# A change to a kernel

A Trainium2 kernel in raw Bass. Each change is traced through the code before it is run; then its result is given, and at the end why.

## The inputs

From the reference program:

~~~python
D_MODEL = 2048
BATCH = 1
SEQ = 256
DEPTH = 2
N_MIXERS = 2
N_MLA_LAYERS = (DEPTH + 1) // 2
N_SB_LAYERS = DEPTH // 2
MLA_HEADS = 16
Q_LORA_RANK = 512
KV_LORA_RANK = 512
QK_NOPE_DIM = 128
QK_ROPE_DIM = 64
V_HEAD_DIM = 128
ROPE_THETA = 10000.0
SB_HEADS = 16
SB_HEAD_DIM = 128
D_FF = ((8 * D_MODEL + 3 * 256 - 1) // (3 * 256)) * 256
Q_BLOCK = 128
RMS_EPS = 1e-6
kernel_name = "hybrid_mla_stickbreaking_trunk"
_drawn_inputs = setup_inputs
def setup_inputs(seed: int = 0) -> dict:
    key = jax.random.key(seed)
    ks = jax.random.split(key, 16)
    def dense(k, shape):
        return jax.random.normal(k, shape, jnp.float32) * (shape[-2] ** -0.5)
    def gain(k, shape):
        return 1.0 + 0.02 * jax.random.normal(k, shape, jnp.float32)
    x = jax.random.normal(ks[0], (BATCH, SEQ, D_MODEL), jnp.float32)
    positions = jnp.broadcast_to(jnp.arange(SEQ, dtype=jnp.int32), (BATCH, SEQ))
    return {
        "x": x,
        "positions": positions,
        "attn_norm": gain(ks[1], (DEPTH, D_MODEL)),
        "mla_w_in": dense(ks[2], (N_MLA_LAYERS, D_MODEL, Q_LORA_RANK + KV_LORA_RANK + QK_ROPE_DIM)),
        "mla_q_norm": gain(ks[3], (N_MLA_LAYERS, Q_LORA_RANK)),
        "mla_kv_norm": gain(ks[4], (N_MLA_LAYERS, KV_LORA_RANK)),
        "mla_w_uq": dense(ks[5], (N_MLA_LAYERS, Q_LORA_RANK, MLA_HEADS * (QK_NOPE_DIM + QK_ROPE_DIM))),
        "mla_w_ukv": dense(ks[6], (N_MLA_LAYERS, KV_LORA_RANK, MLA_HEADS * (QK_NOPE_DIM + V_HEAD_DIM))),
        "mla_w_o": dense(ks[7], (N_MLA_LAYERS, MLA_HEADS * V_HEAD_DIM, D_MODEL)),
        "sb_w_in": dense(ks[8], (N_SB_LAYERS, D_MODEL, 3 * SB_HEADS * SB_HEAD_DIM)),
        "sb_w_o": dense(ks[9], (N_SB_LAYERS, SB_HEADS * SB_HEAD_DIM, D_MODEL)),
        "ffn_norm": gain(ks[10], (DEPTH, D_MODEL)),
        "ffn_w_gate_up": dense(ks[11], (DEPTH, D_MODEL, 2 * D_FF)),
        "ffn_w_down": dense(ks[12], (DEPTH, D_FF, D_MODEL)),
        "final_norm": gain(ks[13], (D_MODEL,)),
    }
def setup_inputs(seed=0):
    import zlib
    import numpy as np
    out = dict(_drawn_inputs(seed))
    spreads = {}
    factors = {'attn_norm': 3.774,
     'mla_q_norm': 8.0,
     'mla_kv_norm': 8.0,
     'ffn_norm': 2.836,
     'final_norm': 2.764}
    for name, (base, spread) in spreads.items():
        noise = np.random.default_rng([zlib.crc32(name.encode()), seed]).standard_normal(out[name].shape)
        drawn = base * np.exp(spread * noise) if base else spread * noise
        out[name] = __import__('jax').numpy.asarray(drawn.astype(out[name].dtype))
    for name, factor in factors.items():
        out[name] = (out[name] * factor).astype(out[name].dtype)
    return out
~~~

## The kernel

This version passes the check below. Parts that the changes do not touch are left out, as marked.

~~~python
from contextlib import ExitStack
import numpy as np
import concourse.bass as bass
from concourse import mybir
F32 = mybir.dt.float32
F32R = mybir.dt.float32r
BF16 = mybir.dt.bfloat16
I32 = mybir.dt.int32
ACT = mybir.ActivationFunctionType
ALU = mybir.AluOpType
AX_X = mybir.AxisListType.X
P = 128
M = 2
D = 2048
KD = D // P
LORA = 512
KL = LORA // P
NOPE, ROPE, VD = 128, 64, 128
HEADS, GH = 16, 4
# ... lines 20 to 22 left out
CW = 512
PAIRS = FF // CW
HW = 1024
RAW, CUT = 8, 4
LA = 3
EPS = 1e-6
MLA_SCALE = float(NOPE + ROPE) ** -0.5
SB_SCALE = float(128) ** -0.5
MASKED = -1e30
# ... lines 32 to 39 stand in the diff
        count, fills = 0, [0] * RAW
# ... lines 41 to 61 stand in the diff
        if j + LA < b.n:
# ... lines 63 to 65 left out
        k = self.bodies.index(b) + 1
        return (self.bodies[k], 0, j + LA - b.n) if k < len(self.bodies) else None
# ... lines 68 to 78 stand in the diff
        "sb0": Body("sb0", 24), "sb": Body("sb", 24, GROUPS - 1),
        "wo1a": Body("wo1a", 16), "wo1b": Body("wo1b", 16),
# ... lines 81 to 83 left out
    st = Stream(list(bodies.values()))
# ... lines 85 to 91 left out
    def src_mla(g):
        def src(it, j):
# ... lines 94 to 115 left out
    with ExitStack() as ctx:
# ... lines 117 to 121 left out
        def sb(name, shape, dt):
            off = (top[0] + 63) // 64 * 64
            top[0] = off + size(shape, dt)
            return at(name, shape, dt, off)
        def sem(name):
            return ctx.enter_context(nc.semaphore(name))
# ... lines 128 to 130 left out
        gfin = at("gfin", [P, D], F32, top[0] - size([P, KD, M * P], F32R))
        w_raw = sb("w_raw", [P, RAW, HW], F32)
        w_hi = sb("w_hi", [P, CUT, HW], F32R)
        w_lo = sb("w_lo", [P, CUT, HW], F32R)
# ... lines 135 to 163 left out
        sg = sb("sg", [P, M, CW], F32)
        hm = sb("hm", [P, M, CW], F32)
        junk = [t_[:, :, :].rearrange("p m c -> p (m c)").bitcast(BF16) for t_ in (sg, hm)]
# ... lines 167 to 172 left out
        NG = 4 * KD + 2 * KL
        gain_rows = sb("gain_rows", [NG, P], F32)
        gain = sb("gain", [P, NG], F32)
        pos_i = sb("pos_i", [P, M], I32)
        pos_f = sb("pos_f", [P, M], F32)
        inv_f = sb("inv_f", [P, ROPE // 2], F32)
        ang = sb("ang", [P, M, ROPE // 2], F32)
        turns = sb("turns", [P, M, ROPE // 2], F32)
        red_s = sb("red_s", [P, M, ROPE // 2], F32)
        red_c = sb("red_c", [P, M, ROPE // 2], F32)
        rope_c = sb("rope_c", [P, M, ROPE], F32)
        rope_s = sb("rope_s", [P, M, ROPE], F32)
        r_t1 = sb("r_t1", [P, M, GH, ROPE], F32)
        r_t2 = sb("r_t2", [P, M, GH, ROPE], F32)
        kr = sb("kr", [P, M, ROPE], F32)
# ... lines 188 to 193 stand in the diff
        nt = sb("nt", [P, M], F32)
        rstd = sb("rstd", [P, M], F32)
# ... lines 196 to 209 left out
        landed = [sem(f"w_landed{s}") for s in range(RAW)]
# ... lines 211 to 217 stand in the diff
        pool_step = sem("pool_step")
        gain_full = sem("gain_full")
        gain_done = sem("gain_done")
        acc_free = [[sem(f"acc{a}{m}_free") for m in range(M)] for a in range(2)]
        tp_full = [sem(f"tp{b}_full") for b in range(2)]
        tp_free = [sem(f"tp{b}_free") for b in range(2)]
        t_hi_done = sem("t_hi_done")
        ssq_done = sem("ssq_done")
        ms_done = sem("ms_done")
        ln_done = sem("ln_done")
        y0_done = sem("y0_done")
        rstd_done = sem("rstd_done")
        dve_step = sem("dve_step")
        rope_ready = sem("rope_ready")
        angles_done = sem("angles_done")
        sin_done = sem("sin_done")
        pos_landed = sem("pos_landed")
# ... lines 235 to 237 left out
        sb_scale_done = sem("sb_scale_done")
# ... lines 239 to 245 stand in the diff
        exp_done = sem("exp_done")
# ... lines 247 to 257 left out
        a_done = sem("a_masked")
# ... lines 259 to 272 stand in the diff
                    dst = w_raw[:, s, :].rearrange("p (t c) -> p t c", t=src.shape[1])
                    sp.dma_start(dst, src).then_inc(landed[s], 16)
            for b in st.bodies:
                if b.iters == 1:
                    load(b, 0)
# ... lines 278 to 285 stand in the diff
            pool.memset(ident_h[:, :], 0.0).then_inc(pool_step, 1)
# ... lines 287 to 302 left out
        ACC0 = {"win": 0, "mla": 2}
        ACC1 = {"win": 0, "mla": 1}
# ... lines 305 to 312 left out
        UH = KD // 4
        TP0 = {"win": 0, "lat": UH, "mla": UH + 3}
# ... lines 315 to 326 left out
        N_ATTN0, N_Q, N_KV, N_FFN0, N_ATTN1, N_FFN1, N_FINAL = range(7)
        @block.tensor
        def _(pe):
            def products(b, it, j, a, hi, lo, k0, nk, n, c0=0, first=False, last=False, free=None):
                if free is not None and not (isinstance(free, int) and free == 0):
# ... lines 332 to 339 stand in the diff
                        xh = hi[:, k0 + k, m * P:(m + 1) * P]
# ... lines 341 to 344 left out
                mm.then_inc(half_used, 1)
            def turn(b, before, tiles):
# ... lines 347 to 350 left out
                mm.then_inc(tp_full[b], 1)
# ... lines 352 to 363 stand in the diff
                             free=free if j == 0 else None)
# ... lines 365 to 429 left out
            def mla_group(b, it, g, before):
# ... lines 431 to 435 left out
                for j in range(3, 7):
                    a, k = (j - 3) // 2, (j - 3) % 2
                    if isinstance(g, int) and g == 0 and j == 3:
                        pe.wait_ge(tp_free[0], TP0["lat"] + 2)
                        pe.wait_ge(tp_free[1], TP1["lat"] + 2)
# ... lines 441 to 447 stand in the diff
                            pe.wait_ge(pv_free, heads0 + 2 * j + 2)
                    products(b, 0, j, j // 8, ot_hi, ot_lo, 2 * (j % 8), 2, CW, first=j % 8 == 0,
                             last=j % 8 == 7,
# ... lines 451 to 456 stand in the diff
                    products(b, it, j, j // 8, xt_hi, xt_lo, 2 * (j % 8), 2, CW, first=j % 8 == 0,
                             last=j % 8 == 7, free=c + (ACC0, ACC1)[j // 8][gu] if j % 8 == 0 else None)
# ... lines 459 to 462 left out
            def turn_pair(layer, c, u):
                if u == 0:
                    for m in range(M):
                        pe.wait_ge(acc_free[1][m], c + (ACC1[f"gu{layer}"] + 1))
                turn(u, c + (TP0, TP1)[u][f"pair{layer}"], tiles_of(hm, 2 * u))
# ... lines 468 to 476 stand in the diff
                             free=ACC1[gu] if j == 8 else None)
# ... lines 478 to 483 left out
                with pe.Fori(0, 2) as it:
                    for j in range(44):
                        a, k = j // 22, j % 22
                        if k == 20:
                            pe.wait_ge(tp_free[0], TP0[f"pair{layer}"] + PAIRS)
# ... lines 489 to 526 left out
            def sb_group(b, it, g, attention):
                a0, a1 = g * 2 + ACC0["sb"], g + ACC1["sb"]
                for j in range(24):
# ... lines 530 to 532 left out
                    attention(j)
# ... lines 534 to 540 stand in the diff
                products(b, 0, j, 1, xt_hi, xt_lo, 2 * (j % 8), 2, CW, first=j == 8, last=j == 15)
# ... lines 542 to 556 left out
            pe.wait_ge(tp_free[0], TP0["lat"] + 1)
            pe.wait_ge(tp_free[1], TP1["lat"] + 1)
            mla_group(bodies["mla0"], 0, 0, latents_and_kr)
# ... lines 560 to 570 stand in the diff
                c = j // 8
                products(b, 0, j, c % 2, xt_hi, xt_lo, 2 * (j % 8), 2, CW, first=j % 8 == 0,
                         last=j % 8 == 7, free=(0, ACC1["sb"], ACC0["sb"] + 1)[c] if j % 8 == 0 else None)
# ... lines 574 to 580 stand in the diff
            def cut(target):
# ... lines 582 to 591 stand in the diff
                    for j in range(b.n):
                        cut(st.ahead(b, 0, j))
                        side(b, 0, j)
                else:
                    with act.Fori(0, b.iters) as it:
                        for j in range(b.n):
                            cut(st.ahead(b, it, j))
                            side(b, it, j)
            def chunk_full(b, it, j):
                act.wait_ge(half_used, st.number(b, it, j) + 1)
            def turned_hi(u, count, thi, dst, gains):
                act.wait_ge(tp_full[u], count)
# ... lines 604 to 606 left out
                else:
                    act.activation(dst[:, 0, :], tp[u][:, 0:M * P], ACT.Copy, scale=gain[:, gains:gains + 1])
                    act.activation(dst[:, 1, :], tp[u][:, M * P:], ACT.Copy,
                                   scale=gain[:, gains + 1:gains + 2]).then_inc(t_hi_done, 1)
# ... lines 611 to 618 stand in the diff
                act.wait_ge(ms_done, norm + 1)
                if norm:
                    act.wait_ge(rstd_done, norm)
                act.activation(ln_ms[:, :], ms[:, :], ACT.Ln).then_inc(ln_done, 1)
                act.wait_ge(ln_done, norm + 1)
                act.activation(y0[:, :], ln_ms[:, :], ACT.Exp, scale=-0.5).then_inc(y0_done, 1)
# ... lines 625 to 638 stand in the diff
               .then_inc(small_landed, 16)
            act.dma_start(gain_rows[G_Q:G_Q + KL, :], mla_q_norm.rearrange("l (k p) -> (l k) p", p=P))\
# ... lines 641 to 651 stand in the diff
            act.wait_ge(gain_done, 1)
            turned_h("win", 0, G_ATTN[0])
            turned_h("win", 1, G_ATTN[0])
            small_junk = [pb[:, m, :].bitcast(BF16)[:, 0:LORA] for m in range(M)]
            def side_win(b, it, j):
                phase_start("win", N_ATTN0, G_ATTN[0], j)
                if j == 7:
                    chunk_full(b, it, j)
                    act.wait_ge(rstd_done, N_ATTN0 + 1)
                    act.activation(sg[:, 0, :], acc[0][0][:, :], ACT.Copy, scale=rstd[:, 0:1])\
                       .then_inc(acc_free[0][0], 1)
# ... lines 663 to 673 stand in the diff
                       .then_inc(acc_free[1][0], 1)
# ... lines 675 to 682 stand in the diff
                    act.activation(qkt[:, x_, :, :], tp[(x_ + 1) % 2][:, :].rearrange("p (s c) -> p s c", s=2),
                                   ACT.Copy).then_inc(tp_free[(x_ + 1) % 2], 1)
                def exps(x_):
                    act.wait_ge(max_done, g * GH + (x_ + 1))
                    a = x_ % 2
                    act.activation(pb[:, a, 0:P], sc[:, 0:P], ACT.Exp, bias=nmax_s[:, a, 0:1], scale=MLA_SCALE,
                                   accum_out=psums[:, a, 0:1])
                    act.activation(pb[:, a, P:3 * P], sc[:, P:3 * P], ACT.Exp, bias=nmax_s[:, a, 1:2],
                                   scale=MLA_SCALE, accum_out=psums[:, a, 1:2]).then_inc(exp_done, 1)
                if j == 0:
                    q_k(0)
                elif j == 1:
                    q_k(1)
                    q_k(2)
# ... lines 697 to 702 stand in the diff
                elif j == 4:
                    exps(3)
                if 3 <= j <= 6:
                    out_hi(g * GH + (j - 3), ot_slot(g, j - 3))
            def ot_slot(g, x_):
                return bass.ds(g * GH + x_, 1)
            def out_hi(head, slot):
                act.wait_ge(pv_full, head + 1)
                act.activation(ot_hi[:, slot, :], pv[:, 0:M * P], ACT.Copy).then_inc(o_hi_done, 1)
            def mla_take(b, it, j, g):
                if j == 2:
                    chunk_full(b, it, j)
                    q_ = qg[:, 0, :, :].rearrange("p h c -> p (h c)")
                    act.activation(q_[:, 0:CW], acc[0][0][:, :], ACT.Copy, scale=rstd_q[:, 0:1])\
                       .then_inc(acc_free[0][0], 1)
                    act.activation(q_[:, CW:], acc[1][0][:, 0:256], ACT.Copy, scale=rstd_q[:, 0:1])\
                       .then_inc(acc_free[1][0], 1)
                if j in (4, 6):
                    a = (j - 4) // 2
                    chunk_full(b, it, j)
                    act.activation(kvg[:, 0, 2 * a:2 * a + 2, :].rearrange("p h c -> p (h c)"),
                                   acc[a][0][:, :], ACT.Copy, scale=rstd_kv[:, 0:1])\
                       .then_inc(acc_free[a][0], 1)
            def side_mla0(b, it, j):
# ... lines 727 to 730 left out
                if j == 1:
                    act.wait_ge(tp_full[0], TP0["lat"] + 3)
                    act.activation(krt[:, :, :], tp[0][:, :].rearrange("p (s c) -> p s c", s=2), ACT.Copy)\
                       .then_inc(tp_free[0], 1)
# ... lines 735 to 746 stand in the diff
                    act.wait_ge(acc_free[1][m], c + ACC1[f"gu{layer}"])
# ... lines 748 to 751 left out
                          hid_hi[:, bass.ds(c * 4 + 2 * u, 2), :], None)
# ... lines 753 to 762 stand in the diff
                        act.wait_ge(rstd_done, norm + 1)
# ... lines 764 to 796 left out
            def sb_take(b, it, j):
                if j % 8 == 7:
                    c = j // 8
                    chunk_full(b, it, j)
                    act.activation((sq, sk, sv)[c][:, 0, :], acc[c % 2][0][:, :], ACT.Copy,
                                   scale=(rstd_q, rstd, rstd)[c][:, 0:1]).then_inc(acc_free[c % 2][0], 1)
            def side_sb0(b, it, j):
                phase_start("sb", N_ATTN1, G_ATTN[1], j)
                if j == 7:
                    act.wait_ge(rstd_done, N_ATTN1 + 1)
# ... lines 807 to 811 left out
            run("win", side_win)
# ... lines 813 to 844 stand in the diff
            steps = [0]
            def chain(ins):
                steps[0] += 1
                ins.then_inc(dve_step, 1)
                dve.wait_ge(dve_step, steps[0])
            def cut(target):
                if target is None:
# ... lines 852 to 858 stand in the diff
                if b.iters == 1:
                    for j in range(b.n):
                        cut(st.ahead(b, 0, j))
                        side(b, 0, j)
                else:
                    with dve.Fori(0, b.iters) as it:
                        for j in range(b.n):
                            cut(st.ahead(b, it, j))
                            side(b, it, j)
            def chunk_full(b, it, j):
                dve.wait_ge(half_used, st.number(b, it, j) + 1)
            def turned_lo(u, count, lo, hi, gains):
# ... lines 871 to 874 left out
                else:
# ... lines 876 to 880 left out
                    ins.then_inc(tp_free[u], 1)
            def turned_h(phase, u, g0):
                turned_lo(u % 2, THI[phase] + u + 1, xt_lo[:, 2 * u:2 * u + 2, :], xt_hi[:, 2 * u:2 * u + 2, :],
                          g0 + 2 * u)
            def mean_square(norm, width):
                dve.wait_ge(ssq_done, M * (norm + 1))
                dve.tensor_scalar(ms[:, :], ssq[:, :], 1.0 / width, EPS, ALU.mult, ALU.add).then_inc(ms_done, 1)
            def refine(norm, out_):
                dve.wait_ge(y0_done, norm + 1)
                if norm:
                    dve.wait_ge(rstd_done, norm)
# ... lines 892 to 894 left out
                dve.tensor_tensor(out_[:, :], y0[:, :], nt[:, :], ALU.mult).then_inc(rstd_done, 1)
# ... lines 896 to 937 stand in the diff
                t1, t2 = r_t1[:, m, 0:heads, :], r_t2[:, m, 0:heads, :]
                dve.tensor_tensor(t1, x_, cos, ALU.mult).then_inc(step_sem, 1)
                dve.tensor_tensor(t2[:, :, 0:R2], x_[:, :, R2:], sin[:, :, 0:R2], ALU.mult).then_inc(step_sem, 1)
                dve.tensor_tensor(t2[:, :, R2:], x_[:, :, 0:R2], sin[:, :, R2:], ALU.mult).then_inc(step_sem, 1)
                dve.wait_ge(step_sem, before + 3)
                for o in outs:
                    dve.tensor_tensor(o, t1, t2, ALU.add).then_inc(done, 1)
            def side_win(b, it, j):
                phase_start("win", N_ATTN0, G_ATTN[0], j)
                if j == 7:
                    chunk_full(b, it, j)
                    dve.wait_ge(rstd_done, N_ATTN0 + 1)
                    dve.tensor_scalar(sg[:, 1, :], acc[0][1][:, :], rstd[:, 1:2], None, ALU.mult)\
# ... lines 951 to 956 stand in the diff
                    refine(N_Q, rstd_q)
# ... lines 958 to 961 left out
                if j == 16:
# ... lines 963 to 967 left out
                    dve.wait_ge(rope_ready, 1)
# ... lines 969 to 1026 left out
            def mla_take(b, it, j, g):
                if j == 2:
                    chunk_full(b, it, j)
                    q_ = qg[:, 1, :, :].rearrange("p h c -> p (h c)")
                    dve.tensor_scalar(q_[:, 0:CW], acc[0][1][:, :], rstd_q[:, 1:2], None, ALU.mult)\
                       .then_inc(acc_free[0][1], 1)
                    dve.tensor_scalar(q_[:, CW:], acc[1][1][:, 0:256], rstd_q[:, 1:2], None, ALU.mult)\
                       .then_inc(acc_free[1][1], 1)
                if j == 3:
                    for m in range(M):
                        dve.wait_ge(acc_free[0][m], g * 2 + ACC0["mla"] + 1)
                        dve.wait_ge(acc_free[1][m], g * 2 + ACC1["mla"] + 1)
                        qr = qg[:, m, :, NOPE:NOPE + ROPE]
                        turn_by_angles(qr, m, GH, q_step, g * 6 + 3 * m, [qrg[:, m, :, :]], q_rope)
                if j in (4, 6):
                    a = (j - 4) // 2
                    chunk_full(b, it, j)
                    dve.tensor_scalar(kvg[:, 1, 2 * a:2 * a + 2, :].rearrange("p h c -> p (h c)"),
                                      acc[a][1][:, :], rstd_kv[:, 1:2], None, ALU.mult)\
                       .then_inc(acc_free[a][1], 1)
            def side_mla0(b, it, j):
# ... lines 1048 to 1050 left out
                    refine(N_KV, rstd_kv)
                if j == 1:
# ... lines 1053 to 1070 stand in the diff
                    if j % 22 == 21:
                        add_chunk(b, it, j, j // 22, it * 2 + n + j // 22)
                return adds
            def times_up(layer, b, it, c):
                chunk_full(b, it, 15)
                for m in range(M):
                    dve.wait_ge(acc_free[0][m], c + (ACC0[f"gu{layer}"] + 1))
# ... lines 1078 to 1082 left out
                turned_lo(u, c * 2 + (THI[f"pair{layer}"] + u + 1), hid_lo[:, k, :], hid_hi[:, k, :], None)
# ... lines 1084 to 1091 stand in the diff
                        dve.wait_ge(rstd_done, norm + 1)
# ... lines 1093 to 1126 left out
            def sb_take(b, it, j):
                if j % 8 == 7:
                    c = j // 8
                    chunk_full(b, it, j)
                    dve.tensor_scalar((sq, sk, sv)[c][:, 1, :], acc[c % 2][1][:, :],
                                      (rstd_q, rstd, rstd)[c][:, 1:2], None, ALU.mult)\
# ... lines 1133 to 1139 stand in the diff
                    dve.wait_ge(sb_scale_done, 1)
# ... lines 1141 to 1150 left out
            def side_wo1(b, it, j):
# ... lines 1152 to 1158 stand in the diff
            turned_h("sb", 1, G_ATTN[1])
# ... lines 1160 to 1177 stand in the diff
    import concourse.bacc as _bacc
# ... lines 1179 to 1190 left out
~~~

## The check

Each version is built for the chip and then run in the instruction-level simulator with its race detector on. The run must end, and the outputs must be finite and agree with the reference within bounds. A version can fail by a data race, a semaphore race, a deadlock, NaN or inf, wrong values, a read of memory that it has not written, or a refusal by the build. The simulator fills memory that was never written with NaN and refuses most reads of bytes that still belong to an earlier tile.

## Change 1, to the kernel above

~~~diff
--- before.py
+++ after.py
@@ -32,8 +32,12 @@
 BIG = 3.0e38
 THETA = 10000.0
 class Body:
-    def __init__(self, name, n, iters=1):
-        self.name, self.n, self.iters = name, n, iters
+    def __init__(self, name, n, iters=1, slot0=0):
+        self.name, self.n, self.iters, self.slot0 = name, n, iters, slot0
+    def raw(self, j):
+        return (self.slot0 + j) % RAW
+    def cut(self, j):
+        return (self.slot0 + j) % CUT
 class Stream:
     def __init__(self, bodies):
         self.bodies = bodies
@@ -41,21 +45,22 @@
         last_raw, last_cut = {}, {}
         for b in bodies:
             b.base, b.fills = count, list(fills)
-            b.per = [len(range(s, b.n, RAW)) for s in range(RAW)]
+            b.per = [sum(b.raw(j) == s for j in range(b.n)) for s in range(RAW)]
             b.raw_gap, b.cut_gap = {}, {}
             for it in range(b.iters):
                 for j in range(b.n):
                     r = b.base + it * b.n + j
-                    if j % RAW in last_raw:
-                        b.raw_gap[j] = min(b.raw_gap.get(j, RAW), r - last_raw[j % RAW])
-                    if j % CUT in last_cut:
-                        b.cut_gap[j] = min(b.cut_gap.get(j, CUT), r - last_cut[j % CUT])
-                    last_raw[j % RAW] = last_cut[j % CUT] = r + 1
+                    if b.raw(j) in last_raw:
+                        b.raw_gap[j] = min(b.raw_gap.get(j, RAW), r - last_raw[b.raw(j)])
+                    if b.cut(j) in last_cut:
+                        b.cut_gap[j] = min(b.cut_gap.get(j, CUT), r - last_cut[b.cut(j)])
+                    last_raw[b.raw(j)] = last_cut[b.cut(j)] = r + 1
             count += b.iters * b.n
             fills = [f + b.iters * q for f, q in zip(fills, b.per)]
         for b, nxt in zip(bodies, bodies[1:]):
             if b.iters > 1:
                 for j in range(LA):
+                    assert b.slot0 == nxt.slot0 == 0
                     assert b.base + b.iters * b.n == nxt.base and b.fills[j] + b.iters * b.per[j] == nxt.fills[j]
                     b.cut_gap[j] = min(b.cut_gap[j], nxt.cut_gap[j])
     def ahead(self, b, it, j):
@@ -68,11 +73,11 @@
     def number(self, b, it, j):
         return it * b.n + (b.base + j)
     def landed(self, b, it, j):
-        return it * (16 * b.per[j % RAW]) + 16 * (b.fills[j % RAW] + j // RAW + 1)
+        return it * (16 * b.per[b.raw(j)]) + 16 * (b.fills[b.raw(j)] + j // RAW + 1)
 def trunk(nc, x, positions, attn_norm, mla_w_in, mla_q_norm, mla_kv_norm, mla_w_uq, mla_w_ukv,
           mla_w_o, sb_w_in, sb_w_o, ffn_norm, ffn_w_gate_up, ffn_w_down, final_norm, inv_freq, out):
     bodies = {
-        "win": Body("win", 17),
+        "win": Body("win", 17, slot0=7),
         "mla0": Body("mla0", 7), "mla": Body("mla", 7, GROUPS - 1),
         "wo0a": Body("wo0a", 16), "wo0b": Body("wo0b", 16),
         "gu0a": Body("gu0a", 16), "gu0": Body("gu0", 16, PAIRS - 1), "down0": Body("down0", 44, 2),
@@ -188,6 +193,7 @@
         kr_pad = sb("kr_pad", [P, 2, M, P], F32)
         krt = sb("krt", [P, 2, M * P], F32)
         ssq = sb("ssq", [P, M], F32)
+        ssq_part = sb("ssq_part", [P, M, D // CW], F32)
         ms = sb("ms", [P, M], F32)
         ln_ms = sb("ln_ms", [P, M], F32)
         y0 = sb("y0", [P, M], F32)
@@ -211,7 +217,7 @@
         hi_done = sem("w_hi_done")
         lo_done = sem("w_lo_done")
         half_used = sem("w_half_used")
-        x_landed = sem("x_landed")
+        x_landed = [sem(f"x_landed{c}") for c in range(2)]
         small_landed = sem("small_landed")
         gfin_landed = sem("gfin_landed")
         consts_done = sem("consts_done")
@@ -239,7 +245,9 @@
         nmax_done = sem("nmax_done")
         prec_done = sem("prec_done")
         ssp_step = sem("ssp_step")
-        out_ready = sem("out_ready")
+        gained = sem("gained")
+        out_act = sem("out_ready_act")
+        out_dve = sem("out_ready_dve")
         q_rope = sem("q_rope_done")
         sc_full = sem("scores_full")
         max_done = sem("max_done")
@@ -259,14 +267,15 @@
         out_stored = sem("out_stored")
         G_ATTN, G_FFN, G_Q, G_KV = (0, KD), (2 * KD, 3 * KD), 4 * KD, 4 * KD + KL
         block = ctx.enter_context(nc.Block())
+        x_v = x[0].rearrange("(m p) d -> p m d", p=P)
+        out_v = out[0].rearrange("(m p) d -> p m d", p=P)
         @block.sync
         def _(sp):
-            x_v = x[0].rearrange("(m p) d -> p m d", p=P)
             for m in range(M):
-                sp.dma_start(h[:, m, :], x_v[:, m, :]).then_inc(x_landed, 16)
+                sp.dma_start(h[:, m, 0:HW], x_v[:, m, 0:HW]).then_inc(x_landed[0], 16)
             def load(b, it):
                 for j in range(b.n):
-                    s = j % RAW
+                    s = b.raw(j)
                     if j in b.raw_gap:
                         sp.wait_ge(lo_done, st.number(b, it, j) - b.raw_gap[j])
                     src = source[b.name](it, j)
@@ -278,8 +287,13 @@
                 else:
                     with sp.Fori(0, b.iters) as it:
                         load(b, it)
-            sp.wait_ge(half_used, st.number(bodies["down1a"], 0, 0) + 1)
-            sp.dma_start(gfin[:, :], final_norm.partition_broadcast(P)).then_inc(gfin_landed, 16)
+                if b is bodies["down1a"]:
+                    sp.wait_ge(half_used, st.number(b, 0, 0) + 1)
+                    sp.dma_start(gfin[:, :],
+                                 final_norm.partition_broadcast(P)).then_inc(gfin_landed, 16)
+            for m in range(M):
+                sp.wait_ge(out_dve, m + 1)
+                sp.dma_start(out_v[:, m, HW:], h[:, m, HW:]).then_inc(out_stored, 16)
         @block.gpsimd
         def _(pool):
             pool.memset(ident[:, :], 0.0).then_inc(pool_step, 1)
@@ -332,8 +346,8 @@
                     for m in range(M):
                         pe.wait_ge(acc_free[a][m], free)
                 pe.wait_ge(lo_done, st.number(b, it, j) + 1)
-                wh = w_hi[:, j % CUT, :].rearrange("p (t c) -> p t c", t=nk)
-                wl = w_lo[:, j % CUT, :].rearrange("p (t c) -> p t c", t=nk)
+                wh = w_hi[:, b.cut(j), :].rearrange("p (t c) -> p t c", t=nk)
+                wl = w_lo[:, b.cut(j), :].rearrange("p (t c) -> p t c", t=nk)
                 for k in range(nk):
                     for m in range(M):
                         o = acc[a][m][:, c0:c0 + n]
@@ -352,12 +366,15 @@
             def tiles_of(src, k):
                 return [src[:, m, kk * P:(kk + 1) * P] for kk in (k, k + 1) for m in range(M)]
             def turn_h(phase, u):
+                for m in range(M):
+                    if phase == "win":
+                        pe.wait_ge(x_landed[u // 4], 16 * M)
+                    else:
+                        pe.wait_ge(acc_free[u // 2 % 2][m], (ACC0, ACC1)[u // 2 % 2][phase] - 1 + u // 4)
                 turn(u % 2, (TP0, TP1)[u % 2][phase] + u // 2, tiles_of(h, 2 * u))
             def turned_h(phase, u):
                 pe.wait_ge(tp_free[u % 2], (TP0, TP1)[u % 2][phase] + u // 2 + 1)
             def first_chunk(phase, b, free):
-                turn_h(phase, 0)
-                turn_h(phase, 1)
                 for j in range(8):
                     turned_h(phase, j)
                     products(b, 0, j, 0, xt_hi, xt_lo, 2 * j, 2, CW, first=j == 0, last=j == 7,
@@ -441,7 +458,7 @@
                     products(b, it, j, a, ct_hi, ct_lo, KL + 2 * k, 2, CW, first=k == 0, last=k == 1,
                              free=(a0 + 1, a1 + 1)[a] if k == 0 else None)
                     before(j)
-            def project_out(b, phase, attention, heads0):
+            def project_out(b, phase, attention, heads0, nxt=None):
                 for j in range(16):
                     if attention:
                         if j < 8:
@@ -451,6 +468,8 @@
                              free=(ACC0, ACC1)[j // 8][phase] + (0 if attention else 1) if j % 8 == 0 else None)
                     if attention:
                         attention(j)
+                    elif j in (12, 13):
+                        turn_h(nxt, j - 12)
             def gate_up(layer, b, it, c):
                 gu, pr = f"gu{layer}", f"pair{layer}"
                 for j in range(16):
@@ -468,9 +487,6 @@
             def ffn(layer):
                 first, loop = bodies[f"gu{layer}a"], bodies[f"gu{layer}"]
                 gu = f"gu{layer}"
-                for m in range(M):
-                    pe.wait_ge(acc_free[0][m], ACC0[gu])
-                    pe.wait_ge(acc_free[1][m], ACC1[gu])
                 first_chunk(gu, first, ACC0[gu])
                 for j in range(8, 16):
                     products(first, 0, j, 1, xt_hi, xt_lo, 2 * (j % 8), 2, CW, first=j == 8, last=j == 15,
@@ -534,7 +550,8 @@
             pe.wait_ge(consts_done, CONSTS)
             pe.wait_ge(small_landed, 16 * SMALL)
             pe.transpose(sc[:, 0:NG], gain_rows[:, :], ident[0:NG, 0:NG]).then_inc(gain_full, 1)
-            pe.wait_ge(x_landed, 16 * M)
+            turn_h("win", 0)
+            turn_h("win", 1)
             b = bodies["win"]
             first_chunk("win", b, 0)
             for j in range(8, 16):
@@ -560,11 +577,10 @@
             with pe.Fori(0, GROUPS - 1) as it:
                 mla_group(bodies["mla"], it, it + 1, lambda j: mla_attention(it, j))
             project_out(bodies["wo0a"], "wo0", lambda j: mla_attention(GROUPS - 1, j), 0)
-            project_out(bodies["wo0b"], "wo0", None, 0)
+            project_out(bodies["wo0b"], "wo0", None, 0, "gu0")
             ffn(0)
-            for m in range(M):
-                pe.wait_ge(acc_free[0][m], ACC0["sb"])
-                pe.wait_ge(acc_free[1][m], ACC1["sb"])
+            turn_h("sb", 0)
+            turn_h("sb", 1)
             b = bodies["sb0"]
             first_chunk("sb", b, ACC0["sb"])
             for j in range(8, 24):
@@ -574,7 +590,7 @@
             with pe.Fori(0, GROUPS - 1) as it:
                 sb_group(bodies["sb"], it, it + 1, lambda j: sb_attention(it, j))
             project_out(bodies["wo1a"], "wo1", lambda j: sb_attention(GROUPS - 1, j), HEADS)
-            project_out(bodies["wo1b"], "wo1", None, HEADS)
+            project_out(bodies["wo1b"], "wo1", None, HEADS, "gu1")
             ffn(1)
         @block.scalar
         def _(act):
@@ -582,10 +598,10 @@
                 if target is None:
                     return
                 b, it, j = target
-                act.wait_ge(landed[j % RAW], st.landed(b, it, j))
+                act.wait_ge(landed[b.raw(j)], st.landed(b, it, j))
                 if j in b.cut_gap:
                     act.wait_ge(half_used, st.number(b, it, j) - b.cut_gap[j])
-                act.activation(w_hi[:, j % CUT, :], w_raw[:, j % RAW, :], ACT.Copy).then_inc(hi_done, 1)
+                act.activation(w_hi[:, b.cut(j), :], w_raw[:, b.raw(j), :], ACT.Copy).then_inc(hi_done, 1)
             def run(name, side):
                 b = bodies[name]
                 if b.iters == 1:
@@ -611,8 +627,8 @@
             def turned_h(phase, u, g0):
                 turned_hi(u % 2, (TP0, TP1)[u % 2][phase] + u // 2 + 1, None,
                           xt_hi[:, 2 * u:2 * u + 2, :], g0 + 2 * u)
-            def squares(norm, src, scratch):
-                for m in range(M):
+            def squares(src, scratch, halves=range(M)):
+                for m in halves:
                     act.activation(scratch[m], src[:, m, :], ACT.Square, accum_out=ssq[:, m:m + 1])\
                        .then_inc(ssq_done, 1)
             def root(norm):
@@ -625,14 +641,18 @@
             def phase_start(phase, norm, g0, j):
                 if j + 2 < 8:
                     turned_h(phase, j + 2, g0)
-                if j == 2:
-                    squares(norm, h, junk)
-                if j == 3:
+                if j in (5, 6):
+                    if j == 5:
+                        if phase == "win":
+                            act.wait_ge(x_landed[0], 16 * M)
+                            act.wait_ge(x_landed[1], 16 * M)
+                        else:
+                            for m in range(M):
+                                act.wait_ge(acc_free[0][m], ACC0[phase])
+                                act.wait_ge(acc_free[1][m], ACC1[phase])
+                    squares(h, junk, [j - 5])
+                if j == 7:
                     root(norm)
-            with nc.allow_non_contiguous_dma(reason="256 positions, once"):
-                act.dma_start(pos_i[:, :], positions.rearrange("b (m p) -> p (b m)", p=P))\
-                   .then_inc(pos_landed, 16)
-            act.dma_start(inv_f[:, :], inv_freq.partition_broadcast(P)).then_inc(pos_landed, 16)
             act.dma_start(gain_rows[0:2 * KD, :], attn_norm.rearrange("l (k p) -> (l k) p", p=P))\
                .then_inc(small_landed, 16)
             act.dma_start(gain_rows[2 * KD:4 * KD, :], ffn_norm.rearrange("l (k p) -> (l k) p", p=P))\
@@ -641,11 +661,13 @@
                .then_inc(small_landed, 16)
             act.dma_start(gain_rows[G_KV:G_KV + KL, :], mla_kv_norm.rearrange("l (k p) -> (l k) p", p=P))\
                .then_inc(small_landed, 16)
-            act.wait_ge(angles_done, 1)
+            for m in range(M):
+                act.dma_start(h[:, m, HW:], x_v[:, m, HW:]).then_inc(x_landed[1], 16)
+            with nc.allow_non_contiguous_dma(reason="256 positions, once"):
+                act.dma_start(pos_i[:, :], positions.rearrange("b (m p) -> p (b m)", p=P))\
+                   .then_inc(pos_landed, 16)
+            act.dma_start(inv_f[:, :], inv_freq.partition_broadcast(P)).then_inc(pos_landed, 16)
             R2 = ROPE // 2
-            act.activation(rope_s[:, :, R2:], red_s[:, :, :], ACT.Sin).then_inc(sin_done, 1)
-            act.activation(rope_c[:, :, 0:R2], red_c[:, :, :], ACT.Sin).then_inc(sin_done, 1)
-            act.activation(rope_c[:, :, R2:], red_c[:, :, :], ACT.Sin).then_inc(sin_done, 1)
             act.preload_act_table_set("natural_log_exp_and_others")
             for j in range(LA):
                 cut((bodies["win"], 0, j))
@@ -663,11 +685,17 @@
                 if j == 8:
                     act.wait_ge(acc_free[0][0], 1)
                     act.wait_ge(acc_free[0][1], 1)
-                    squares(N_Q, sg, small_junk)
+                    squares(sg, small_junk)
                 if j == 9:
                     root(N_Q)
                     turned_hi(0, TP0["lat"] + 1, None, ct_hi[:, 0:2, :], G_Q)
                     turned_hi(1, TP1["lat"] + 1, None, ct_hi[:, 2:4, :], G_Q + 2)
+                if j == 11:
+                    act.wait_ge(angles_done, 1)
+                    act.activation(rope_s[:, :, R2:], red_s[:, :, :], ACT.Sin).then_inc(sin_done, 1)
+                    act.activation(rope_c[:, :, 0:R2], red_c[:, :, :], ACT.Sin).then_inc(sin_done, 1)
+                    act.activation(rope_c[:, :, R2:], red_c[:, :, :], ACT.Sin).then_inc(sin_done, 1)
+                    act.preload_act_table_set("natural_log_exp_and_others")
                 if j == 15:
                     chunk_full(b, it, j)
                     act.activation(hm[:, 0, :], acc[1][0][:, :], ACT.Copy, scale=rstd[:, 0:1])\
@@ -675,8 +703,8 @@
                 if j == 16:
                     act.wait_ge(acc_free[1][0], 1)
                     act.wait_ge(acc_free[1][1], 1)
-                    squares(N_KV, hm, small_junk)
-            def mla_attention(g, j):
+                    squares(hm, small_junk)
+            def mla_attention(g, j, take_q=lambda: None):
                 v0, v1 = g * 5 + TP0["mla"], g * 4 + TP1["mla"]
                 def q_k(x_):
                     act.wait_ge(tp_full[(x_ + 1) % 2], (v1, v0)[x_ % 2] + (1, 2, 2, 3)[x_])
@@ -697,6 +725,7 @@
                     exps(0)
                 elif j == 2:
                     q_k(3)
+                    take_q()
                     exps(1)
                 elif j == 3:
                     exps(2)
@@ -735,12 +764,18 @@
                     act.wait_ge(rstd_done, N_KV + 1)
                 mla_take(b, it, j, 0)
             def side_mla(b, it, j):
-                mla_attention(it, j)
-                mla_take(b, it, j, it + 1)
+                mla_attention(it, j, lambda: mla_take(b, it, 2, it + 1))
+                if j != 2:
+                    mla_take(b, it, j, it + 1)
             def side_wo0(b, it, j):
                 mla_attention(GROUPS - 1, j)
             def side_none(b, it, j):
                 pass
+            def first_turns(layer):
+                def side(b, it, j):
+                    if j in (12, 13):
+                        turned_h(f"gu{layer}", j - 12, G_FFN[layer])
+                return side
             def silu(layer, b, it, c):
                 chunk_full(b, it, 7)
                 for m in range(M):
@@ -753,10 +788,6 @@
             def ffn(layer):
                 norm = (N_FFN0, N_FFN1)[layer]
                 gu = f"gu{layer}"
-                act.wait_ge(acc_free[1][0], ACC1[gu])
-                act.wait_ge(acc_free[1][1], ACC1[gu])
-                turned_h(gu, 0, G_FFN[layer])
-                turned_h(gu, 1, G_FFN[layer])
                 def side_first(b, it, j):
                     phase_start(gu, norm, G_FFN[layer], j)
                     if j == 7:
@@ -813,32 +844,39 @@
             run("mla0", side_mla0)
             run("mla", side_mla)
             run("wo0a", side_wo0)
-            run("wo0b", side_none)
+            run("wo0b", first_turns(0))
             ffn(0)
             run("down0", side_none)
             act.preload_act_table_set("natural_log_exp_and_others")
-            act.wait_ge(acc_free[1][0], ACC1["sb"])
-            act.wait_ge(acc_free[1][1], ACC1["sb"])
             turned_h("sb", 0, G_ATTN[1])
             turned_h("sb", 1, G_ATTN[1])
             run("sb0", side_sb0)
             run("sb", side_sb)
             run("wo1a", lambda b, it, j: sb_attention(GROUPS - 1, j))
-            run("wo1b", side_none)
+            run("wo1b", first_turns(1))
             ffn(1)
-            run("down1a", side_none)
-            run("down1b", side_none)
+            def last_squares(n0):
+                def side(b, it, j):
+                    if j % 22 == 21:
+                        a = j // 22
+                        n = n0 + a
+                        for m in range(M):
+                            act.wait_ge(acc_free[a][m], (ACC0, ACC1)[a]["down1"] + n // 2 + 1)
+                            act.activation(junk[m][:, n * CW:(n + 1) * CW], h[:, m, n * CW:(n + 1) * CW],
+                                           ACT.Square, accum_out=ssq_part[:, m, n:n + 1]).then_inc(ssq_done, 1)
+                return side
+            run("down1a", last_squares(0))
             act.preload_act_table_set("natural_log_exp_and_others")
+            run("down1b", last_squares(2))
+            root(N_FINAL)
+            act.wait_ge(rstd_done, N_FINAL + 1)
+            act.wait_ge(gained, 3 * M)
             for m in range(M):
-                act.wait_ge(acc_free[1][m], ACC1["end"])
-            squares(N_FINAL, h, junk)
-            root(N_FINAL)
-            out_v = out[0].rearrange("(m p) d -> p m d", p=P)
-            for n in range(2 * M):
-                m, c = n // 2, n % 2
-                act.wait_ge(out_ready, n + 1)
-                act.dma_start(out_v[:, m, c * HW:(c + 1) * HW], h[:, m, c * HW:(c + 1) * HW])\
-                   .then_inc(out_stored, 16)
+                act.activation(h[:, m, 0:HW], h[:, m, 0:HW], ACT.Copy, scale=rstd[:, m:m + 1])\
+                   .then_inc(out_act, 1)
+            for m in range(M):
+                act.wait_ge(out_act, m + 1)
+                act.dma_start(out_v[:, m, 0:HW], h[:, m, 0:HW]).then_inc(out_stored, 16)
             act.wait_ge(out_stored, 16 * 2 * M)
         @block.vector
         def _(dve):
@@ -852,7 +890,7 @@
                     return
                 b, it, j = target
                 dve.wait_ge(hi_done, st.number(b, it, j) + 1)
-                dve.tensor_tensor(w_lo[:, j % CUT, :], w_raw[:, j % RAW, :], w_hi[:, j % CUT, :].bitcast(F32),
+                dve.tensor_tensor(w_lo[:, b.cut(j), :], w_raw[:, b.raw(j), :], w_hi[:, b.cut(j), :].bitcast(F32),
                                   ALU.subtract).then_inc(lo_done, 1)
             def run(name, side):
                 b = bodies[name]
@@ -896,42 +934,41 @@
             def phase_start(phase, norm, g0, j):
                 if j + 2 < 8:
                     turned_h(phase, j + 2, g0)
-                if j == 2:
+                if j == 6:
                     mean_square(norm, D)
-                if j == 4:
+                if j == 7:
                     refine(norm, rstd)
-            R2 = ROPE // 2
-            TWO_PI = 2.0 * np.pi
-            C1 = 6.28125
-            C2 = float(np.float32(np.round((TWO_PI - C1) * 2.0 ** 21) / 2.0 ** 21))
-            C3 = TWO_PI - C1 - C2
-            ROUND = 1.5 * 2.0 ** 23
-            PI_LESS = 3.1415925
-            dve.wait_ge(pos_landed, 32)
-            chain(dve.tensor_copy(pos_f[:, :], pos_i[:, :]))
-            for m in range(M):
-                ins = dve.tensor_scalar(ang[:, m, :], inv_f[:, :], pos_f[:, m:m + 1], None, ALU.mult)
-            chain(ins)
-            chain(dve.tensor_scalar(turns[:, :, :], ang[:, :, :], 1.0 / TWO_PI, ROUND, ALU.mult, ALU.add))
-            chain(dve.tensor_scalar(turns[:, :, :], turns[:, :, :], ROUND, None, ALU.subtract))
-            for c in (C1, C2, C3):
-                chain(dve.scalar_tensor_tensor(out=ang[:, :, :], in0=turns[:, :, :], scalar=-c, in1=ang[:, :, :],
-                                               op0=ALU.mult, op1=ALU.add))
-            chain(dve.tensor_scalar(red_c[:, :, :], ang[:, :, :], np.pi / 2, None, ALU.add))
-            chain(dve.tensor_scalar(turns[:, :, :], red_c[:, :, :], np.pi, -TWO_PI, ALU.is_gt, ALU.mult))
-            chain(dve.tensor_tensor(red_c[:, :, :], red_c[:, :, :], turns[:, :, :], ALU.add))
-            chain(dve.tensor_scalar(red_c[:, :, :], red_c[:, :, :], PI_LESS, -PI_LESS, ALU.min, ALU.max))
-            dve.tensor_scalar(red_s[:, :, :], ang[:, :, :], PI_LESS, -PI_LESS, ALU.min, ALU.max)\
-               .then_inc(angles_done, 1)
             dve.wait_ge(gain_full, 1)
             dve.tensor_copy(gain[:, :], sc[:, 0:NG]).then_inc(gain_done, 1)
-            dve.wait_ge(sin_done, 3)
-            dve.tensor_scalar(rope_s[:, :, 0:R2], rope_s[:, :, R2:], -1.0, None, ALU.mult).then_inc(rope_ready, 1)
             for j in range(LA):
                 cut((bodies["win"], 0, j))
             dve.wait_ge(gain_done, 1)
             turned_h("win", 0, G_ATTN[0])
             turned_h("win", 1, G_ATTN[0])
+            R2 = ROPE // 2
+            def reduce_angles():
+                TWO_PI = 2.0 * np.pi
+                C1 = 6.28125
+                C2 = float(np.float32(np.round((TWO_PI - C1) * 2.0 ** 21) / 2.0 ** 21))
+                C3 = TWO_PI - C1 - C2
+                ROUND = 1.5 * 2.0 ** 23
+                PI_LESS = 3.1415925
+                dve.wait_ge(pos_landed, 32)
+                chain(dve.tensor_copy(pos_f[:, :], pos_i[:, :]))
+                for m in range(M):
+                    ins = dve.tensor_scalar(ang[:, m, :], inv_f[:, :], pos_f[:, m:m + 1], None, ALU.mult)
+                chain(ins)
+                chain(dve.tensor_scalar(turns[:, :, :], ang[:, :, :], 1.0 / TWO_PI, ROUND, ALU.mult, ALU.add))
+                chain(dve.tensor_scalar(turns[:, :, :], turns[:, :, :], ROUND, None, ALU.subtract))
+                for c in (C1, C2, C3):
+                    chain(dve.scalar_tensor_tensor(out=ang[:, :, :], in0=turns[:, :, :], scalar=-c, in1=ang[:, :, :],
+                                                   op0=ALU.mult, op1=ALU.add))
+                chain(dve.tensor_scalar(red_c[:, :, :], ang[:, :, :], np.pi / 2, None, ALU.add))
+                chain(dve.tensor_scalar(turns[:, :, :], red_c[:, :, :], np.pi, -TWO_PI, ALU.is_gt, ALU.mult))
+                chain(dve.tensor_tensor(red_c[:, :, :], red_c[:, :, :], turns[:, :, :], ALU.add))
+                chain(dve.tensor_scalar(red_c[:, :, :], red_c[:, :, :], PI_LESS, -PI_LESS, ALU.min, ALU.max))
+                dve.tensor_scalar(red_s[:, :, :], ang[:, :, :], PI_LESS, -PI_LESS, ALU.min, ALU.max)\
+                   .then_inc(angles_done, 1)
             def turn_by_angles(x_, m, heads, step_sem, before, outs, done):
                 cos = rope_c[:, m, :].unsqueeze(1).broadcast_to([P, heads, ROPE])
                 sin = rope_s[:, m, :].unsqueeze(1).broadcast_to([P, heads, ROPE])
@@ -951,6 +988,12 @@
                        .then_inc(acc_free[0][1], 1)
                 if j == 8:
                     mean_square(N_Q, LORA)
+                if j == 6:
+                    reduce_angles()
+                if j == 12:
+                    dve.wait_ge(sin_done, 3)
+                    dve.tensor_scalar(rope_s[:, :, 0:R2], rope_s[:, :, R2:], -1.0, None, ALU.mult)\
+                       .then_inc(rope_ready, 1)
                 if j == 9:
                     turned_lo(0, THI["lat"] + 1, ct_lo[:, 0:2, :], ct_hi[:, 0:2, :], G_Q)
                     turned_lo(1, THI["lat"] + 2, ct_lo[:, 2:4, :], ct_hi[:, 2:4, :], G_Q + 2)
@@ -1053,18 +1096,24 @@
                     dve.wait_ge(rstd_done, N_KV + 1)
                 mla_take(b, it, j, 0)
             def side_mla(b, it, j):
+                if j == 2:
+                    dve.wait_ge(tp_full[0], it * 5 + (TP0["mla"] + 3))
+                    mla_take(b, it, j, it + 1)
                 mla_attention(it, j)
-                mla_take(b, it, j, it + 1)
+                if j != 2:
+                    mla_take(b, it, j, it + 1)
             def add_chunk(b, it, j, a, n):
                 chunk_full(b, it, j)
                 cols = bass.ds(n * CW, CW)
                 for m in range(M):
                     dve.tensor_tensor(h[:, m, cols], acc[a][m][:, :], h[:, m, cols], ALU.add)\
                        .then_inc(acc_free[a][m], 1)
-            def wo_adds(n):
+            def wo_adds(n, layer=None):
                 def adds(b, it, j):
                     if j % 8 == 7:
                         add_chunk(b, it, j, j // 8, n + j // 8)
+                    if layer is not None and j in (12, 13):
+                        turned_h(f"gu{layer}", j - 12, G_FFN[layer])
                 return adds
             def down_adds(n):
                 def adds(b, it, j):
@@ -1084,8 +1133,6 @@
             def ffn(layer):
                 norm = (N_FFN0, N_FFN1)[layer]
                 gu = f"gu{layer}"
-                turned_h(gu, 0, G_FFN[layer])
-                turned_h(gu, 1, G_FFN[layer])
                 def side_first(b, it, j):
                     phase_start(gu, norm, G_FFN[layer], j)
                     if j == 15:
@@ -1133,7 +1180,7 @@
                        .then_inc(acc_free[c % 2][1], 1)
             def side_sb0(b, it, j):
                 phase_start("sb", N_ATTN1, G_ATTN[1], j)
-                if j == 5:
+                if j == 7:
                     dve.wait_ge(rstd_done, N_ATTN1 + 1)
                     dve.tensor_scalar(rstd_q[:, :], rstd[:, :], SB_SCALE, None, ALU.mult)\
                        .then_inc(sb_scale_done, 1)
@@ -1152,7 +1199,7 @@
                 sb_attention(GROUPS - 1, j)
                 wo_adds(0)(b, it, j)
             run("wo0a", side_wo0)
-            run("wo0b", wo_adds(2))
+            run("wo0b", wo_adds(2, 0))
             ffn(0)
             run("down0", down_adds(0))
             turned_h("sb", 0, G_ATTN[1])
@@ -1160,18 +1207,29 @@
             run("sb0", side_sb0)
             run("sb", side_sb)
             run("wo1a", side_wo1)
-            run("wo1b", wo_adds(2))
+            run("wo1b", wo_adds(2, 1))
             ffn(1)
             run("down1a", down_adds(0))
-            run("down1b", down_adds(2))
-            mean_square(N_FINAL, D)
+            def side_last(b, it, j):
+                if j in (1, 2, 25):
+                    n = {1: 0, 2: 1, 25: 2}[j]
+                    dve.wait_ge(gfin_landed, 16)
+                    dve.wait_ge(ssq_done, M * N_FINAL + M * (n + 1))
+                    c = slice(n * CW, (n + 1) * CW)
+                    for m in range(M):
+                        dve.tensor_tensor(h[:, m, c], h[:, m, c], gfin[:, c], ALU.mult).then_inc(gained, 1)
+                down_adds(2)(b, it, j)
+            run("down1b", side_last)
+            dve.wait_ge(ssq_done, M * N_FINAL + M * (D // CW))
+            chain(dve.tensor_reduce(ssq[:, :], ssq_part[:, :, :], AX_X, ALU.add))
+            dve.tensor_scalar(ms[:, :], ssq[:, :], 1.0 / D, EPS, ALU.mult, ALU.add).then_inc(ms_done, 1)
             refine(N_FINAL, rstd)
             dve.wait_ge(rstd_done, N_FINAL + 1)
-            dve.wait_ge(gfin_landed, 16)
-            for n in range(2 * M):
-                m, c = n // 2, slice((n % 2) * HW, (n % 2 + 1) * HW)
-                dve.scalar_tensor_tensor(out=h[:, m, c], in0=h[:, m, c], scalar=rstd[:, m:m + 1],
-                                         in1=gfin[:, c], op0=ALU.mult, op1=ALU.mult).then_inc(out_ready, 1)
+            dve.wait_ge(gained, 3 * M)
+            for m in range(M):
+                dve.tensor_scalar(h[:, m, HW:3 * CW], h[:, m, HW:3 * CW], rstd[:, m:m + 1], None, ALU.mult)
+                dve.scalar_tensor_tensor(out=h[:, m, 3 * CW:], in0=h[:, m, 3 * CW:], scalar=rstd[:, m:m + 1],
+                                         in1=gfin[:, 3 * CW:], op0=ALU.mult, op1=ALU.mult).then_inc(out_dve, 1)
 _INS = ["x", "positions", "attn_norm", "mla_w_in", "mla_q_norm", "mla_kv_norm", "mla_w_uq", "mla_w_ukv",
         "mla_w_o", "sb_w_in", "sb_w_o", "ffn_norm", "ffn_w_gate_up", "ffn_w_down", "final_norm"]
 def kernel(**inputs):
~~~

### Trace

1. The diff, in order.
- `Body` gains `slot0`, `raw(j)`, `cut(j)`; `Stream` and `landed` use them; `win` gets `slot0=7`. Touches `w_raw`, `w_hi`, `w_lo`, `landed[]`.
- `ssq_part` added, 32 bytes per partition. `x_landed` becomes two semaphores; `out_ready` becomes `gained`, `out_act`, `out_dve`.
- The x load is split by column half between the SP and ACT queues. The gfin load moves between bodies; SP stores the upper output half.
- PE: `turn_h` gets its own waits; the first two turns move into `wo0b`/`wo1b` at j=12, 13, or before `first_chunk`.
- ACT: squares at j=5, 6, root at j=7, Sin at win j=11, `take_q` before `exps(1)`, `first_turns`, `last_squares`, scaling of the lower output half.
- DVE: `reduce_angles` at win j=6, rope sign at j=12, early q take at mla j=2, first turns, `side_last`, a new final.

2. Slots. Does win leave the ring where mla0 expects it? Win chunk 0 is raw 7, chunk 1 raw 0, chunk 16 is (7+16)%8 = 7; cut slots run 3, 0, 1, ... up to 23%4 = 3. mla0 starts at raw 0, cut 0. `landed` for raw 7 gives counts 1, 2, 3 at j=0, 8, 16 through `j // RAW + 1`; raw 0 gives 1, 2 at j=1, 9. `per` is 3 for slot 7 and 2 elsewhere, so mla0 chunk 0 waits for 16*(2+0+1) = 48, its third fill.

3. Gaps. mla0 chunk 0 (number 17) reuses raw 0 from chunk 9: `last_raw` = 10, gap 7, `lo_done` >= 10. Cut 0 was chunk 13: gap 3, `half_used` >= 14, waited for at ACT step 14, when PE can finish chunk 13 unaided. A middle trip, win chunk 8: raw 7, gap 7, `lo_done` >= 1. Slot 7 next fills at wo0a j=7, where the gap is capped at 8, a later and therefore safe target. The loop bodies and their successors have slot0 = 0, so the new assert holds.

4. x load. Each `x_landed[c]` receives two DMAs, 32 in all, and the waits are for 16*M = 32, so no partial sum can satisfy them. `turn_h` for u reads columns 256u to 256u+255: u=0..3 lie in columns 0..1023 (`x_landed[0]`), u=4..7 in the rest. ACT squares wait for both. `pos_landed` still totals 32 for two DMAs.

5. `turn_h` in later phases. Column chunk n = u//2 is added from acc n%2. u=0, 1 wait for `acc_free[0]` at ACC0-1, the free of n=0; u=2, 3 at ACC1-1 for n=1; u=4, 5 at ACC0; u=6, 7 at ACC1. These match `add_chunk` over two wo bodies, and over two trips of down0. The removed full waits are thereby replaced, and `products` still waits for bank reuse.

6. Early turns in wo0b. Can PE, ACT and DVE block each other? PE issues `turn_h("gu0", 0)` after product 12; n=0 was added at wo0a j=7. ACT and DVE at step 12 first cut chunk 15, then wait. Product 12 was cut at step 9. No cycle. Do the writes to `xt_hi`/`xt_lo` slots 0..3 hit a live reader? Even if the unseen allocation overlapped them with `ot_hi`/`ot_lo`, wo0b reads slots 0..3 at j=8, 9, and `tp_full` follows product 12; matmuls complete in program order by the Trainium skill's TensorE page.

7. Squares and root. ACT steps 5 and 6 give `ssq_done` 2(norm+1); DVE step 6 writes `ms`; ACT step 7 roots; DVE step 7 refines. ACT silu or the win copy into `sg` follows the `ms_done` wait, so junk reuse is ordered. Before reading h, ACT waits for `acc_free` at ACC0 and ACC1, which DVE reached before this body. For sb, `rstd_q` scaling moves to j=7, after `refine` at the same step; ordered by `rstd_done`.

8. Rope. DVE step 6 issues the angles after `mean_square`; ACT step 11 waits for `angles_done`; DVE step 12 waits for `sin_done` 3 after cutting chunk 15, whose hi half ACT cuts in its step 12, after step 11. `rope_ready` is waited for at j=16. The `chain` counter follows issue order. Sin now sits between two preloads; the ScalarE page says the back end loads a table before each activation that needs one.

9. Early q take. Can `qg` still be in use? ACT writes it after `q_k(3)`, which waits for `tp_full[0]` >= v0+3, v0 = 5g+TP0. DVE waits for `it*5 + (TP0["mla"] + 3)`, the same count: 3, 8, 13 above the base for it=0, 1, 2. Transposes finish in order, so heads 0..3 have left `qg`. Could DVE wait for a turn that needs its own step-2 attention work? Head 3's tp[0] predecessor is freed by ACT `q_k(1)` at step 1. Whether PE issues something dependent on DVE's step 2 ahead of that turn lies in lines left out; no printed line shows such a dependence, and ACT's `q_k(3)` stands ahead of `exps(1)`.

10. `last_squares`. With n0=0, ACT waits for ACC["down1"]+1 on each bank; with n0=2, for +2, matching `down_adds`. The `junk` writes at j=21 follow product 21 through `acc_free`, and PE waited for all pairs at k=20, so `hm` has been transposed. `ssq_done` starts at 12: the DVE waits are 14 (j=1), 16 (j=2), 18 (j=25), and 20 at the end. The n=2 square is made at ACT step 21, after DVE's add at step 21. No cycle.

11. gfin. SP waits for `half_used` of down1a chunk 0 after issuing all its loads; later loads needed that product anyway. DVE waits for `gfin_landed` before its first use.

12. Final. `ssq_part` has all eight cells per partition written before the reduce, and the reduce is chained before `ms`. The gained chunks are 0, 1, 2. ACT scales columns 0..1023 after `rstd_done` 7 and `gained` 6. DVE scales 1024..1535 by rstd alone, and 1536..2047 by rstd and gfin. Each column gets both factors once. `out_dve` rides on the second of two DVE instructions; is the first done? The Trainium skill gives VectorE a strict FIFO whose next op starts after the pipe drains (a held exception only delays), so the later completion covers it. `out_stored` totals 64 = 16*2*M.

13. Operands: ACT Copy with an SBUF pointer scale and fp32 SBUF output is legal; the DVE `tensor_tensor` operands start at partition 0. Three more semaphores and 32 bytes are small.

14. Weighing: no printed line leads to a fault. The riskiest access is the early overwrite of `qg`, closed by `dve.wait_ge(tp_full[0], it * 5 + (TP0["mla"] + 3))` and by `q_k(3)` on ACT. The residual risk is a hang there through unseen PE order. The forecast is a pass.

Verdict before the run: it passes the check (chance of passing: 86 in 100).

### Result

The version passed the check.

## Why change 1 passed

A near version failed with a data race:

~~~text
RaceCondition: Single-core race (core 0)
WRITE(gain_rows_84) without proper synchronization with prior op WRITE(gain_rows_84) that updates small_landed to 16, but this WRITE only waited on small_landed >= 0. Both are SDMA packets (numbered per (queue, engine) ring, over the whole run, in the order their producers registered them): prior is packets on HWDGE queue of Activation (qActDynamicHW) engines 0,1,2,3,4,5,6,7,8,9,10,11,12,13,14,15 (#0 on engine 0); current is packets on HWDGE queue of Activation (qActDynamicHW) engines 0,1,2,3,4,5,6,7,8,9,10,11,12,13,14,15 (#8 on engine 0): same ring (engine 0), but no packet from #0 up to (not [cut]
[cut]
~~~

From that version to this one:

~~~diff
--- before.py
+++ after.py
@@ -288,6 +288,8 @@
                     with sp.Fori(0, b.iters) as it:
                         load(b, it)
-            sp.wait_ge(half_used, st.number(bodies["down1a"], 0, 0) + 1)
-            sp.dma_start(gfin[:, :], final_norm.partition_broadcast(P)).then_inc(gfin_landed, 16)
+                if b is bodies["down1a"]:
+                    sp.wait_ge(half_used, st.number(b, 0, 0) + 1)
+                    sp.dma_start(gfin[:, :],
+                                 final_norm.partition_broadcast(P)).then_inc(gfin_landed, 16)
             for m in range(M):
                 sp.wait_ge(out_dve, m + 1)
@@ -666,12 +668,4 @@
                    .then_inc(pos_landed, 16)
             act.dma_start(inv_f[:, :], inv_freq.partition_broadcast(P)).then_inc(pos_landed, 16)
-            act.dma_start(gain_rows[0:2 * KD, :], attn_norm.rearrange("l (k p) -> (l k) p", p=P))\
-               .then_inc(small_landed, 16)
-            act.dma_start(gain_rows[2 * KD:4 * KD, :], ffn_norm.rearrange("l (k p) -> (l k) p", p=P))\
-               .then_inc(small_landed, 16)
-            act.dma_start(gain_rows[G_Q:G_Q + KL, :], mla_q_norm.rearrange("l (k p) -> (l k) p", p=P))\
-               .then_inc(small_landed, 16)
-            act.dma_start(gain_rows[G_KV:G_KV + KL, :], mla_kv_norm.rearrange("l (k p) -> (l k) p", p=P))\
-               .then_inc(small_landed, 16)
             R2 = ROPE // 2
             act.preload_act_table_set("natural_log_exp_and_others")
~~~

The version avoids the reported race because each `gain_rows` row is loaded once. That gfin is also requested early enough is read from the code; no message reports it.

The near version issues the four `gain_rows` loads twice on the ACT queue, once before the h halves and again after `inv_f`. The message names two writes of `gain_rows_84`, packets #0 and #8, the later having waited only for `small_landed >= 0`. Eight DMAs (four gain, two h, `pos_i`, `inv_f`) stand before the repeat, so the pair is likely the two attn_norm loads. The rule comes from the message and the DMA page: a shared queue or ring does not order two DMAs' writes; a wait on the first one's semaphore does. The second hunk deletes the repeat, so no second write exists.

The other tight place is `if b is bodies["down1a"]:`. At down1b j=1 the DVE waits for `gfin_landed` with cuts done through chunk 4. The near version requests gfin only after all loads; down1b's load 13 needs `lo_done` of chunk 5, so SP and DVE would wait on each other. That hang was not run: the race was reported first. Now SP requests gfin before down1b's loads, after `half_used` of down1a's chunk 0.

On a chip. No chip run of this version is shown, and a pass in the simulator leaves that open.

The trace in hindsight. One aside in step 12 misreads the VectorE page. No single step decided it; steps 2 to 12 address only the risks they name. Step 11 comes nearest to the gfin cycle but of the DVE says only "DVE waits for `gfin_landed` before its first use"; it does not test the wait against SP's down1b loads. The `small_landed` loads are not examined at all. Step 9 leaves PE order to left-out lines; the pass settles its hang doubt for the simulator only. Step 10's "PE waited for all pairs at k=20" rests on lines printed for the two-trip loop. Step 12's "(a held exception only delays)" is false: on the VectorE page a held instruction is the one that waits for every earlier one to finish, and a next op that is not held starts before the drain ends. The completion order of the two VectorE instructions is therefore inferred from the strict FIFO alone, and the page does not call the drain a visibility fence.

To carry over. When DMA starts are moved within a queue, check that each destination is still written once, and that a load another engine now awaits earlier is not queued behind loads needing that engine's progress.
